# A change to a kernel

A Trainium2 kernel in raw Bass. Each change is traced through the code before it is run; then its result is given, and at the end why.

## The inputs

From the reference program:

~~~python
D_MODEL = 1024
BATCH = 1
SEQ = 256
DEPTH = 2
HEAD_DIM = 64
ROPE_THETA = 10000.0
EPS = 1e-6
SWA_WIDTH = D_MODEL // 2
SWA_Q_HEADS = SWA_WIDTH // HEAD_DIM
SWA_KV_HEADS = SWA_Q_HEADS // 4
SWA_GROUP = SWA_Q_HEADS // SWA_KV_HEADS
WINDOW = 128
BLOCK = 128
DIFF_V_DIM = 2 * HEAD_DIM
DIFF_WIDTH = D_MODEL - SWA_WIDTH
DIFF_HEADS = DIFF_WIDTH // DIFF_V_DIM
MIX_WIDTH = SWA_WIDTH + DIFF_WIDTH
COL_QA = SWA_Q_HEADS * HEAD_DIM
COL_KA = SWA_KV_HEADS * HEAD_DIM
COL_VA = SWA_KV_HEADS * HEAD_DIM
COL_QD = DIFF_HEADS * 2 * HEAD_DIM
COL_KD = DIFF_HEADS * 2 * HEAD_DIM
COL_VD = DIFF_HEADS * DIFF_V_DIM
IN_COLS = COL_QA + COL_KA + COL_VA + COL_QD + COL_KD + COL_VD
SPLITS = [COL_QA, COL_QA + COL_KA, COL_QA + COL_KA + COL_VA,
          COL_QA + COL_KA + COL_VA + COL_QD,
          COL_QA + COL_KA + COL_VA + COL_QD + COL_KD]
D_FF = 3584
N_EXPERTS = 8
TOP_K = 2
MOE_ROWS = 256
N_DENSE = (DEPTH + 1) // 2
N_MOE = DEPTH // 2
N_MOD = 6
def setup_inputs(seed: int = 0) -> dict:
    key = jax.random.key(seed)
    ks = jax.random.split(key, 24)
    f32 = jnp.float32
    nrm = lambda k, shape, s: jax.random.normal(k, shape, f32) * s
    D, F, E = D_MODEL, D_FF, N_EXPERTS
    return {
        "x": nrm(ks[0], (BATCH, SEQ, D), 1.0),
        "c": nrm(ks[1], (BATCH, D), 1.0),
        "positions": jnp.broadcast_to(jnp.arange(SEQ, dtype=jnp.int32)[None, :], (BATCH, SEQ)),
        "ada_w": nrm(ks[2], (DEPTH, D, N_MOD * D), D ** -0.5),
        "ada_b": nrm(ks[3], (DEPTH, N_MOD * D), 0.02),
        "norm_mix_g": 1.0 + nrm(ks[4], (DEPTH, D), 0.02),
        "norm_ffn_g": 1.0 + nrm(ks[5], (DEPTH, D), 0.02),
        "w_in": nrm(ks[6], (DEPTH, D, IN_COLS), D ** -0.5),
        "w_out": nrm(ks[7], (DEPTH, MIX_WIDTH, D), MIX_WIDTH ** -0.5),
        "sink": nrm(ks[8], (DEPTH, SWA_Q_HEADS), 0.5),
        "lam_q1": nrm(ks[9], (DEPTH, HEAD_DIM), 0.1),
        "lam_k1": nrm(ks[10], (DEPTH, HEAD_DIM), 0.1),
        "lam_q2": nrm(ks[11], (DEPTH, HEAD_DIM), 0.1),
        "lam_k2": nrm(ks[12], (DEPTH, HEAD_DIM), 0.1),
        "subln_g": 1.0 + nrm(ks[13], (DEPTH, DIFF_V_DIM), 0.02),
        "ffn_w_gate": nrm(ks[14], (N_DENSE, D, F), D ** -0.5),
        "ffn_w_up": nrm(ks[15], (N_DENSE, D, F), D ** -0.5),
        "ffn_w_down": nrm(ks[16], (N_DENSE, F, D), F ** -0.5),
        "router_w": nrm(ks[17], (N_MOE, D, E), D ** -0.5),
        "moe_w_gate": nrm(ks[18], (N_MOE, E, D, F), D ** -0.5),
        "moe_w_up": nrm(ks[19], (N_MOE, E, D, F), D ** -0.5),
        "moe_w_down": nrm(ks[20], (N_MOE, E, F, D), F ** -0.5),
        "final_g": 1.0 + nrm(ks[21], (D,), 0.02),
    }
def setup_inputs(seed=0):
    import zlib
    import numpy as np
    out = dict(_drawn_inputs(seed))
    spreads = {}
    factors = {'norm_mix_g': 2.72,
     'sink': 64.0,
     'lam_q1': 4.274,
     'lam_q2': 2.974,
     'subln_g': 3.343,
     'final_g': 7.581}
    for name, (base, spread) in spreads.items():
        noise = np.random.default_rng([zlib.crc32(name.encode()), seed]).standard_normal(out[name].shape)
        drawn = base * np.exp(spread * noise) if base else spread * noise
        out[name] = __import__('jax').numpy.asarray(drawn.astype(out[name].dtype))
    for name, factor in factors.items():
        out[name] = (out[name] * factor).astype(out[name].dtype)
    return out
~~~

## The kernel

This version passes the check below. Parts that the changes do not touch are left out, as marked.

~~~python
import math
from contextlib import ExitStack
import numpy as np
import concourse.bass as bass
from concourse import mybir
ALU = mybir.AluOpType
ACT = mybir.ActivationFunctionType
AX_X = mybir.AxisListType.X
F32 = mybir.dt.float32
F32R = mybir.dt.float32r
I32 = mybir.dt.int32
U32 = mybir.dt.uint32
P = 128
D = 1024
SEQ = 256
DEPTH = 2
NT = SEQ // P
KD = D // P
HEAD = 64
# ... lines 20 to 25 left out
D_FF = 3584
BLOCK = 512
NB = D_FF // BLOCK
HB = BLOCK // 2
N_EXP = 8
MAX_OVER = 3
N_SLOT = N_EXP + MAX_OVER
SCALE = HEAD ** -0.5
# ... lines 34 to 36 left out
CH = 4096
# ... lines 38 to 42 left out
RING = 3
# ... lines 44 to 47 left out
IN_PARTS, OUT_PARTS = 2 * IN_CHUNKS, 2 * OUT_CHUNKS
IN_BASE = [0, IN_PARTS + OUT_PARTS + NB * PARTS]
OUT_BASE = [b + IN_PARTS for b in IN_BASE]
FF_BASE = [b + OUT_PARTS for b in OUT_BASE]
UNITS = 16
SB = 896
NSB = D_FF // SB
HU = SB // 4
FT = SB // P
CHUNKS = 6
GU_WORDS = 2 * 2 * SB
DOWN_TILES = (4, 3)
ROPE_GROUPS = [[(0, 8, 0)], [(0, 2, 4), (256, 4, 6)], [(0, 8, 8)], [(0, 4, 12)], []]
V_GROUPS = [[], [(128, 128, 0)], [], [(256, 256, 128)], [(0, 256, 384)]]
# ... lines 62 to 67 stand in the diff
    return f * CHUNKS + (i - 1)
def tiles_of(n):
    return (1, 0) if n == 2 * DEPTH else (0, 1)
class Count:
    def __init__(self, sem):
        self.sem, self.n = sem, 0
    def mark(self, instruction):
        instruction.then_inc(self.sem, 1)
# ... lines 76 to 100 left out
def build(nc, x_in, c_in, positions, inv_freq, ada_w, ada_b, mix_g, ffn_g, w_in, w_out, sink,
# ... lines 102 to 104 left out
    with ExitStack() as ctx:
# ... lines 106 to 110 left out
        def place(name, shape, dtype, at=None):
            words = int(np.prod(shape[1:]))
            size = words * 4
            return nc.alloc_sbuf_tensor_at(name, shape, dtype, offset=region(size) if at is None else at)
        at_raw = region(RING * CH * 4)
        W = place("weights", [P, RING, CH], F32, at_raw)
        Hg = place("weights_hi", [P, 2, CH], F32R)
        Lg = place("weights_lo", [P, 2, CH], F32R)
        at = region(2 * CH * 4)
        Hd = place("down_hi", [P, CH], F32R, at)
        Ld = place("down_lo", [P, CH], F32R, at + CH * 4)
# ... lines 122 to 128 stand in the diff
        xn = place("xn", [P, NT, D], F32)
        hTh = place("hT_hi", [P, KD, SEQ], F32R)
        at_low = region(KD * SEQ * 4)
        hTl = place("hT_lo", [P, KD, SEQ], F32R, at_low)
        xsT = place("xsT", [P, KD, SEQ], F32, at_low)
        at = region(3 * 512 * 4)
        modrow = place("modrow", [P, 3, 512], F32, at)
        ysb = place("ysb", [P, D], F32, at)
        at = region(2 * D * 4)
        gate = place("gate", [P, 2, D], F32, at)
        xs_rows = place("xs_rows", [P, D], F32, at)
        fing = place("fing", [P, D], F32)
        at = at_work = region(17 * 1024)
# ... lines 142 to 156 left out
        aTh = place("actT_hi", [P, 2, 2, P], F32R, at + 4096)
        aTl = place("actT_lo", [P, 2, 2, P], F32R, at + 6144)
        m_sg = place("m_sg", [P, 4, HU], F32, at)
# ... lines 160 to 166 stand in the diff
        before = place("before", [P, P], F32)
        mask = place("mask", [P, NT, SEQ], F32)
        vcols = place("vcols", [P, 40], F32)
# ... lines 170 to 184 left out
        modc = place("modc", [P, DEPTH, 6, KD], F32)
        A = place("A", [P, DEPTH, 2, KD], F32)
# ... lines 187 to 210 left out
        w12 = place("w12", [P, 2, NT], F32)
# ... lines 212 to 215 left out
        rank = place("rank", [P, N_EXP + 1], F32)
# ... lines 217 to 220 left out
        dest_f = place("dest_f", [P, NT, 2], F32)
        dest = place("dest", [P, NT * 2], I32)
        sel = place("sel", [P, MAX_OVER, N_EXP], F32)
# ... lines 224 to 229 stand in the diff
        y_rows_flat = y_rows.rearrange("s p n -> (s p) n")
        assert top[0] <= nc.sbuf_usable_end, top[0]
        ps = ctx.enter_context(nc.psum_tensor("ps", [P, 8, 512], F32))
        def sem(name):
            return ctx.enter_context(nc.semaphore(name))
        w_loaded = [sem(f"w_loaded{i}") for i in range(RING)]
        rows_loaded, x_loaded = sem("rows_loaded"), sem("x_loaded")
        consts_loaded, late_loaded = sem("consts_loaded"), sem("late_loaded")
        bias_loaded, table_ready = sem("bias_loaded"), sem("table_ready")
        setup_done, vec_silu, vec_ps, vec_cols = sem("setup_done"), sem("vec_silu"), sem("vec_ps"), sem("vec_cols")
        arg_ready, sin_done, lam_dot, lam_exp = sem("arg_ready"), sem("sin_done"), sem("lam_dot"), sem("lam_exp")
        hi_done, lo_done, parts_used = sem("hi_done"), sem("lo_done"), sem("parts_used")
        ada_used, mod_ready, cols_ps, cols_ready = sem("ada_used"), sem("mod_ready"), sem("cols_ps"), sem("cols_ready")
        gates_ps, gates_ready = sem("gates_ps"), sem("gates_ready")
        sq_done, ms_done, rstd_done, xn_done = sem("sq_done"), sem("ms_done"), sem("rstd_done"), sem("xn_done")
        tr_ps, tr_copied, tr_hi, tr_lo = sem("tr_ps"), sem("tr_copied"), sem("tr_hi"), sem("tr_lo")
        proj_ps, rope_done = sem("proj_ps"), sem("rope_done")
        qkT_ps, qkT_even, qkT_odd = sem("qkT_ps"), sem("qkT_even"), sem("qkT_odd")
        s_ps, max_done, exp_done, probs_done = sem("s_ps"), sem("max_done"), sem("exp_done"), sem("probs_done")
        pt_ps, pt_done, o_ps, o_done = sem("pt_ps"), sem("pt_done"), sem("o_ps"), sem("o_done")
        dsq_done, dms_done, drstd_done, mix_done = sem("dsq_done"), sem("dms_done"), sem("drstd_done"), sem("mix_done")
        wo_ps, x_mixed = sem("wo_ps"), sem("x_mixed")
        gu_ps, silu_done, act_done = sem("gu_ps"), sem("silu_done"), sem("act_done")
        at_ps, at_hi, at_lo = sem("at_ps"), sem("at_hi"), sem("at_lo")
        x_ffn, tile_ps = sem("x_ffn"), sem("tile_ps")
        rw_hi, rw_lo, logit_ps, logits_copied = (
            sem("rw_hi"), sem("rw_lo"), sem("logit_ps"), sem("logits_copied"))
        gap_ready, gap_exp, chosen_ready, pos_ps = (
            sem("gap_ready"), sem("gap_exp"), sem("chosen_ready"), sem("pos_ps"))
        pick_ready, gather_ps, xs_ready = sem("pick_ready"), sem("gather_ps"), sem("xs_ready")
        slot_hi, slot_lo, moe_done = sem("slot_hi"), sem("slot_lo"), sem("moe_done")
        dve_step, out_ready, out_written = sem("dve_step"), sem("out_ready"), sem("out_written")
        m_loaded = [sem(f"m_loaded{i}") for i in range(CHUNKS)]
        m_hi, m_lo, m_used = sem("m_hi"), sem("m_lo"), sem("m_used")
        m_silu, m_act_done, m_at_ps = sem("m_silu"), sem("m_act_done"), sem("m_at_ps")
# ... lines 265 to 272 stand in the diff
                    for g in range(4)]
        row_loads = [
            (vecrows[0:KD, :], c_in[0].rearrange("(k p) -> k p", p=P)),
# ... lines 276 to 298 left out
        def gu_view(t):
            return t[:, 0:GU_WORDS].rearrange("p (k g n) -> p k g n", k=2, g=2)
        def words(i):
            return GU_WORDS if i < 4 else DOWN_TILES[i - 4] * D
# ... lines 303 to 324 left out
        def _(sp):
# ... lines 326 to 358 left out
            def dense():
                gate_v, up_v, down_v = dense_v
                with sp.Fori(0, NB) as j:
                    for c in range(2):
                        value = j * PARTS + (FF_BASE[0] - PARTS + 2 * c + 2)
                        sp.wait_ge(hi_done, value)
                        sp.wait_ge(lo_done, value)
                        dst = W[:, c, :].rearrange("p (k g n) -> p k g n", k=4, g=2)
                        for g, view in enumerate((gate_v, up_v)):
                            src = view[0, bass.ds(j, 1), :, 4 * c:4 * c + 4, :]
                            sp.dma_start(dst[:, :, g, :], src.rearrange("b p k n -> p (b k) n")).then_inc(
                                w_loaded[c], 16)
                    value = j * PARTS + FF_BASE[0]
                    sp.wait_ge(hi_done, value)
                    sp.wait_ge(lo_done, value)
                    src = down_v[0, bass.ds(j, 1), :, :, :]
                    sp.dma_start(W[:, 2, :].rearrange("p (k n) -> p k n", n=D),
                                 src.rearrange("b p k n -> p (b k) n")).then_inc(w_loaded[2], 16)
            def load_gate_up(e, sb, c):
                dst = gu_view(raw[c])
# ... lines 379 to 392 stand in the diff
                elif i == 2:
                    sp.wait_ge(hi_done, OUT_BASE[1] + 4)
                    sp.wait_ge(lo_done, OUT_BASE[1] + 4)
                elif i == 4:
                    sp.wait_ge(parts_used, OUT_BASE[1] + 2)
                else:
                    sp.wait_ge(parts_used, IN_BASE[1] + IN_PARTS)
            def slot(s, e, before, first=False):
                for n in range(NSB):
                    f = n if first else s * NSB + n
                    if n == 1:
                        sp.wait_ge(rows_put, 16 * 2 * NT)
                        if not first:
# ... lines 406 to 414 stand in the diff
                            sp.wait_ge(m_used, chunks_by(f - 1 if first else f + (-1), i))
# ... lines 416 to 429 stand in the diff
            mixer(0)
            sp.wait_ge(ada_used, ADA_CHUNKS + ADA_FIRST)
# ... lines 432 to 434 left out
            with sp.Fori(0, N_EXP - 1) as s:
                slot(s + 1, s + 1, s)
            sp.wait_ge(table_ready, 1)
            with sp.Fori(0, MAX_OVER) as o:
                used = sp.value_load(table[0:1, 1, bass.ds(o, 1)], min_val=0, max_val=1)
                with sp.If(used > 0):
                    prior = sp.value_load(table[0:1, 0, bass.ds(o, 1)], min_val=0, max_val=N_EXP - 1)
                    e = sp.value_load(table[0:1, 0, bass.ds(o + 1, 1)], min_val=0, max_val=N_EXP - 1)
                    slot(o + N_EXP, e, prior)
# ... lines 444 to 450 stand in the diff
            sp.wait_ge(out_written, 16 * NT)
        @block.gpsimd
        def _(pool):
            pool.memset(ident[:], 0.0).then_inc(setup_done, 1)
# ... lines 455 to 482 left out
            pool.wait_ge(rows_filled, 32)
            for t in range(NT):
                for r in range(2):
                    i = 2 * t + r
# ... lines 487 to 499 stand in the diff
            for t in range(NT):
                act.dma_start(x[:, t, :], x_in[0, t * P:t * P + P, :]).then_inc(x_loaded, 16)
            for dst, src in bias_loads(0, slice(0, 1)):
                act.dma_start(dst, src).then_inc(bias_loaded, 16)
            for dst, src in const_loads:
                act.dma_start(dst, src, allow_slow_non_contiguous=True).then_inc(consts_loaded, 16)
            act.wait_ge(rows_loaded, 16 * len(row_loads))
            act.activation(vecrows[0:KD, :], vecrows[0:KD, :], ACT.Silu).then_inc(vec_silu, 1)
            def high(q, wslot, hslot, off, n, loaded, freed):
                act.wait_ge(w_loaded[wslot], loaded)
                if not isinstance(freed, int) or freed > 0:
                    act.wait_ge(parts_used, freed)
                act.activation(halves(hslot)[0][:, off:off + n], W[:, wslot, off:off + n],
                               ACT.Copy).then_inc(hi_done, 1)
# ... lines 514 to 516 left out
            def square(n):
                done, first, step = ((x_loaded, 16 * NT, 0), (x_mixed, 3, 1), (x_ffn, 2, 2), (x_mixed, 7, 1),
# ... lines 519 to 534 left out
            def attention(layer):
# ... lines 536 to 539 left out
                for i in range(UNITS + 2):
# ... lines 541 to 547 left out
                    if i < UNITS:
# ... lines 549 to 552 left out
                        for h in range(2):
                            src = scores[:, par, h, :] if m < 4 else ps[:, 4 + 2 * par + h, 0:SEQ]
                            e = act.activation(E[:, par, h, :], src, ACT.Exp, bias=negm[:, q, h:h + 1],
                                               scale=SCALE, accum_out=sums[:, q, h:h + 1])
# ... lines 557 to 571 left out
            def dense():
# ... lines 573 to 601 left out
                    if not is_last:
                        part(b + 1, 3)
                one(0, False)
# ... lines 605 to 636 stand in the diff
            def slot(s, first=False):
                for n in range(NSB):
                    f = n if first else s * NSB + n
                    begins = first and n == 0
                    for i in range(3):
                        if not begins:
                            chunk_high(f, i, first)
# ... lines 644 to 648 left out
                    if n == NSB - 1:
                        affine(s + 2, 6)
                    if not begins:
                        chunk_high(f, 5, first)
                    act.wait_ge(m_used, chunks_by(f, 3))
                    act.activation(m_sg[:], ps[:, 2:6, 0:HU], ACT.Silu).then_inc(m_silu, 1)
                    if n == NSB - 1:
# ... lines 656 to 664 stand in the diff
            act.activation(cosF[:, :, 1, :], arg[:, 1], ACT.Sin).then_inc(sin_done, 1)
            act.activation(sinS[:, :, 1, :], arg[:, 0], ACT.Sin).then_inc(sin_done, 1)
            act.wait_ge(lam_dot, 1)
            act.activation(lame[:], lams[:], ACT.Exp).then_inc(lam_exp, 1)
            for layer in range(DEPTH):
# ... lines 670 to 673 left out
                for c in range(1, IN_CHUNKS):
                    straight("in", layer, c)
                    if not layer and c == 1:
                        for dst, src in bias_loads(0, slice(1, 3)):
                            act.dma_start(dst, src).then_inc(bias_loaded, 16)
                        act.dma_start(rw[:], router_w[0].rearrange("(k p) e -> p k e", p=P)).then_inc(late_loaded, 16)
                        act.dma_start(fing[:], final_g.partition_broadcast(P)).then_inc(late_loaded, 16)
                straight("out", layer, 0)
                if not layer:
                    act.wait_ge(cols_ps, 1)
                    act.wait_ge(bias_loaded, 128)
                    for dst, src in bias_loads(1, slice(0, 1)):
                        act.dma_start(dst, src).then_inc(bias_loaded, 16)
# ... lines 687 to 689 left out
                if not layer:
                    act.wait_ge(late_loaded, 32)
                    act.activation(rwh[:], rw[:], ACT.Copy).then_inc(rw_hi, 1)
                    act.wait_ge(cols_ps, 2)
                    for dst, src in bias_loads(1, slice(1, 3)):
                        act.dma_start(dst, src).then_inc(bias_loaded, 16)
                straight("out", layer, 1)
                act.wait_ge(parts_used, OUT_BASE[layer])
                if not layer:
# ... lines 699 to 721 stand in the diff
            act.wait_ge(table_ready, 1)
            with act.Fori(0, MAX_OVER) as o:
                used = act.value_load(table[0:1, 1, bass.ds(o, 1)], min_val=0, max_val=1)
                with act.If(used > 0):
                    slot(o + N_EXP)
            extra = act.value_load(table[0:1, 1, MAX_OVER:MAX_OVER + 1], min_val=0, max_val=MAX_OVER)
            last_down(extra + N_EXP)
            square(4)
        @block.vector
        def _(dve):
            step = Count(dve_step)
            def then(instruction):
                dve.wait_ge(dve_step, step.mark(instruction))
            def low(q, wslot, hslot, off, n):
                at = slice(off, off + n)
                hi, lo = halves(hslot)
# ... lines 738 to 743 left out
            def setup():
# ... lines 745 to 749 left out
                for which, quarter in ((0, 0.0), (1, 0.25)):
# ... lines 751 to 753 left out
                    src = ang[:]
                    for part in TWO_PI_PARTS:
                        then(dve.scalar_tensor_tensor(out=arg[:, which], in0=turns[:], scalar=-part, in1=src,
                                                      op0=ALU.mult, op1=ALU.add))
                        src = arg[:, which]
# ... lines 759 to 833 left out
            def rope(layer, c, t):
# ... lines 835 to 843 left out
                for col, heads, tile in ROPE_GROUPS[c]:
                    if last is not None:
                        then(last)
                    src = bank[:, col:col + heads * HEAD].rearrange("p (h a n) -> p h a n", h=heads, a=2)
# ... lines 848 to 866 left out
            def maxima(layer, i):
                u, par, q, m, t = UNITS * layer + i, i % 2, i % 4, pair(i), i // 8
                dve.wait_ge(s_ps, u + 1)
                raw = ps[:, 4 + 2 * par:6 + 2 * par, 0:SEQ]
# ... lines 871 to 940 left out
            def mixed(layer):
# ... lines 942 to 944 left out
                for c in range(OUT_CHUNKS):
                    for t in range(NT):
                        if t == 0:
                            dve.wait_ge(wo_ps, OUT_CHUNKS * layer + c + 1)
                        else:
                            dve.wait_ge(parts_used, OUT_BASE[layer] + 2 * c + 2)
                        cols = slice(512 * c, 512 * c + 512)
                        then(dve.tensor_tensor(tmp[:, t, :], ps[:, 4 + 2 * c + t, :], gate[:, 0, cols], ALU.mult))
                        dve.tensor_tensor(x[:, t, cols], x[:, t, cols], tmp[:, t, :], ALU.add).then_inc(x_mixed, 1)
                    if c == 0:
                        if not layer:
# ... lines 956 to 962 stand in the diff
                base, nu = FF_BASE[0], 4
                part = lambda b, i: low_part(base, b, i)
                def gated(b, i):
                    dve.wait_ge(silu_done, b * nu + (i + 1))
                    dve.tensor_tensor(act_sb[:, i % 2, :], sg[:, i % 2, :], ps[:, 4 + i % 2, HB:2 * HB],
                                      ALU.mult).then_inc(act_done, 1)
                def turned(b, i):
                    dve.wait_ge(at_hi, b * nu + (i + 1))
                    dve.tensor_tensor(aTl[:, i % 2, :, :],
                                      ps[:, 6 + i % 2, 0:2 * P].rearrange("p (k n) -> p k n", k=2),
                                      aTh[:, i % 2, :, :].bitcast(F32), ALU.subtract).then_inc(at_lo, 1)
# ... lines 974 to 992 left out
                    one(j + 1, False)
                one(NB - 1, True)
# ... lines 995 to 1001 stand in the diff
                                  maTh[:].bitcast(F32), ALU.subtract).then_inc(m_at_lo, 1)
            def gated_output(s, taken):
                dve.wait_ge(m_used, taken)
                dve.wait_ge(y_stored, s * 16 + 16)
                dve.tensor_tensor(ysb[:].rearrange("p (h n) -> p h n", h=2), ps[:, 0:2, :],
                                  gate[:, 1, :].rearrange("p (h n) -> p h n", h=2), ALU.mult).then_inc(y_ready, 1)
            def slot(s, first=False):
                for n in range(NSB):
                    f = n if first else s * NSB + n
                    begins = first and n == 0
# ... lines 1012 to 1019 left out
                    if not begins:
                        chunk_low(f, 4)
                        chunk_low(f, 5)
                    dve.wait_ge(m_silu, f + 1)
                    dve.tensor_tensor(m_act[:].rearrange("p (u n) -> p u n", u=4), m_sg[:], ps[:, 2:6, HU:2 * HU],
                                      ALU.mult).then_inc(m_act_done, 1)
                    if n == NSB - 1:
# ... lines 1027 to 1046 stand in the diff
                        dve.wait_ge(tile_ps, 1)
                    else:
                        dve.wait_ge(parts_used, FF_BASE[0] + NB * PARTS)
                    for h in range(2):
                        cols = slice(512 * h, 512 * h + 512)
                        then(dve.tensor_tensor(tmp[:, h, :], ps[:, 2 * t + h, :], gate[:, 1, cols], ALU.mult))
                        dve.tensor_tensor(x[:, t, cols], x[:, t, cols], tmp[:, h, :], ALU.add).then_inc(x_ffn, 1)
            def route():
# ... lines 1055 to 1105 left out
                dve.tensor_copy(dest[:], dest_f[:].rearrange("p t r -> p (t r)")).then_inc(dest_ready, 1)
                then(dve.memset(tabf[:], float(N_EXP - 1)))
                for o in range(MAX_OVER):
                    then(dve.scalar_tensor_tensor(out=sel[:, o, :], in0=rank[:, 0:N_EXP], scalar=float(o),
                                                  in1=over[:], op0=ALU.is_equal, op1=ALU.mult))
                    then(dve.tensor_tensor(sel[:, o, :], sel[:, o, :], iota_row[:, 0:N_EXP], ALU.mult))
                    dve.reduce_sum(tabf[:, 0, o + 1:o + 2], sel[:, o, :], AX_X)
# ... lines 1113 to 1118 stand in the diff
                                  ALU.subtract).then_inc(slot_lo, 1)
            columns()
# ... lines 1121 to 1123 left out
            for layer in range(DEPTH):
                first = [part[:-1] for part in straight_parts("in", layer, 0)]
# ... lines 1126 to 1150 left out
                split_transposed(3 * layer + 2, 1)
                if not layer:
                    dve.wait_ge(rw_hi, 1)
# ... lines 1154 to 1164 stand in the diff
            dve.wait_ge(table_ready, 1)
            with dve.Fori(0, MAX_OVER) as o:
                used = dve.value_load(table[0:1, 1, bass.ds(o, 1)], min_val=0, max_val=1)
                with dve.If(used > 0):
# ... lines 1169 to 1175 stand in the diff
        def _(pe):
            def ada_chunk(layer, n):
                slot, _, loaded = plan[("ada", layer, n)]
# ... lines 1179 to 1219 left out
            def project(kind, layer, c, split=None):
                parts = list(straight_parts(kind, layer, c))
                hslot, n = parts[0][2], parts[0][4] // 4
                hi, lo = (h[:, 0:KD * n].rearrange("p (k n) -> p k n", k=KD) for h in halves(hslot))
# ... lines 1224 to 1243 left out
            def attention(layer):
# ... lines 1245 to 1256 left out
                for i in range(UNITS + 3):
                    if i < UNITS:
# ... lines 1259 to 1261 left out
                        for h in range(2):
# ... lines 1263 to 1266 left out
                            rows = slice(HEAD * h, HEAD * h + HEAD)
# ... lines 1268 to 1294 left out
            def gate_up(i, ks, b, is_first):
                half, t = i // 2, i % 2
                tok = slice(t * P, t * P + P)
                cols = slice(half * HB, half * HB + HB)
# ... lines 1299 to 1315 left out
            def down(i, ns, b, is_first, is_last=False):
                half, t = i // 2, i % 2
# ... lines 1318 to 1322 left out
                for n in ns:
                    k = 2 * half + n
                    for h in range(2):
                        cols = slice(512 * h, 512 * h + 512)
# ... lines 1327 to 1349 left out
            def route():
# ... lines 1351 to 1365 left out
                pe.matmul(ps[:, 5, at[0]], before[:], chosen[:, 0, :], start=True, stop=True)
                for i, first in ((1, ones), (2, ones)):
                    pe.matmul(ps[:, 5, at[i]], first[:], chosen[:, 0, :], start=True, stop=False)
                    mm = pe.matmul(ps[:, 5, at[i]], (before if i == 1 else ones)[:], chosen[:, 1, :],
                                   start=False, stop=True)
                mm.then_inc(pos_ps, 1)
            def gather(n):
# ... lines 1373 to 1387 stand in the diff
                        k = 2 * c + kk
# ... lines 1389 to 1401 stand in the diff
                for k in range(KD):
                    mm = pe.transpose(ps[:, 6 + k // 4, (k % 4) * P:(k % 4) * P + P],
# ... lines 1404 to 1414 stand in the diff
                        expert_gate_up(f, c)
                    if not begins:
                        pe.wait_ge(m_at_hi, f)
                        pe.wait_ge(m_at_lo, f)
# ... lines 1419 to 1425 stand in the diff
                    for j in range(FT):
                        mm = pe.transpose(ps[:, 6 + j // 4, (j % 4) * P:(j % 4) * P + P], m_act[:, j * P:j * P + P],
                                          ident[:])
# ... lines 1429 to 1438 stand in the diff
            pe.wait_ge(vec_cols, 1)
            for layer in range(DEPTH):
                if not layer:
# ... lines 1442 to 1474 left out
            extra = pe.value_load(table[0:1, 1, MAX_OVER:MAX_OVER + 1], min_val=0, max_val=MAX_OVER)
# ... lines 1476 to 1494 left out
~~~

## The check

Each version is built for the chip and then run in the instruction-level simulator with its race detector on. The run must end, and the outputs must be finite and agree with the reference within bounds. A version can fail by a data race, a semaphore race, a deadlock, NaN or inf, wrong values, a read of memory that it has not written, or a refusal by the build. The simulator fills memory that was never written with NaN and refuses most reads of bytes that still belong to an earlier tile.

## Change 1, to the kernel above

~~~diff
--- before.py
+++ after.py
@@ -62,6 +62,8 @@
 QK_TILES = 14
 def pair(i):
     return (i + 4) % 8
+def high_of(f, i):
+    return (i + 2) % 3 if isinstance(f, int) and f == 0 else i % 3
 def chunks_by(f, i):
     if isinstance(f, int) and f == 0:
         return i + 1
@@ -122,7 +124,7 @@
         raw = [place(f"raw{i}", [P, CH], F32, at_raw + i * CH * 4) for i in range(CHUNKS)]
         raw_lo = [place(f"raw_lo{i}", [P, CH], F32R, at_raw + i * CH * 4) for i in range(CHUNKS)]
         raw_hi = [place(f"raw_hi{i}", [P, CH], F32R, at_raw + (CHUNKS + i) * CH * 4) for i in range(3)]
-        yg = place("y_rows", [P, 2, NT, D], F32, at_raw)
+        yg = place("y_rows", [P, 2, NT, D], F32, at_raw + 2 * CH * 4)
         qk = place("qk", [P, NT, QK_TILES * P], F32, at)
         qkT = place("qkT", [P, QK_TILES, SEQ], F32, at + NT * QK_TILES * P * 4)
         x = place("x", [P, NT, D], F32)
@@ -160,7 +162,8 @@
         m_act = place("m_act", [P, SB], F32, at + SB * 4)
         maTh = place("m_actT_hi", [P, FT, P], F32R, at + 2 * SB * 4)
         maTl = place("m_actT_lo", [P, FT, P], F32R, at + 3 * SB * 4)
-        pick = place("pick", [P, NT, P], F32, at + 4 * SB * 4)
+        at_pick = at + 4 * SB * 4
+        pick = place("pick", [P, NT, P], F32, at_pick)
         ident = place("ident", [P, P], F32)
         iota_row = place("iota_row", [P, P], F32)
         ones = place("ones", [P, P], F32)
@@ -224,6 +227,13 @@
         tabf = place("tabf", [P, 2, 4], F32)
         table = place("table", [P, 2, 4], I32)
         done_mark = place("done_mark", [P, 1], F32)
+        last_row = place("last_row", [P, 1], F32)
+        in_last = place("in_last", [P, NT * 2], F32)
+        w_before = place("w_before", [P, NT, 2], F32)
+        w_last = place("w_last", [P, NT, 2], F32)
+        row_last = place("row_last", [P, NT, 2], F32)
+        pickw = place("pickw", [P, NT, P], F32, at_pick)
+        pickT = place("pickT", [P, NT, P], F32, at_pick + NT * P * 4)
         x_rows = nc.dram_tensor("x_rows_of_slots", (N_SLOT + 1, P, D), F32, kind="Internal").ap()
         y_rows = nc.dram_tensor("y_rows_of_slots", (N_SLOT, P, D), F32, kind="Internal").ap()
         x_rows_flat = x_rows.rearrange("s p n -> (s p) n")
@@ -265,8 +275,10 @@
         m_at_hi, m_at_lo = sem("m_at_hi"), sem("m_at_lo")
         dest_ready, rows_filled, rows_put = sem("dest_ready"), sem("rows_filled"), sem("rows_put")
         rows_in, turned_ps = sem("rows_in"), sem("turned_ps")
-        y_ready, y_stored, y_last = sem("y_ready"), sem("y_stored"), sem("y_last")
-        y_got = [sem(f"y_got{t}") for t in range(NT)]
+        y_ready, y_stored, y_got = sem("y_ready"), sem("y_stored"), sem("y_got")
+        first_hi, first_lo, y_early = sem("first_hi"), sem("first_lo"), sem("y_early")
+        pick_last, turned_pick, pick_copied, last_ps = (
+            sem("pick_last"), sem("turned_pick"), sem("pick_copied"), sem("last_ps"))
         def bias_loads(layer, rounds):
             src = ada_b[layer].rearrange("(r g n) -> g r n", r=3, g=4)
             return [(modrow[32 * g:32 * g + 32, rounds, :], src[g][rounds].partition_broadcast(32))
@@ -379,14 +391,14 @@
                 for g, view in enumerate((moe_gate_v, moe_up_v)):
                     src = view[bass.ds(e, 1), sb, :, 2 * c:2 * c + 2, :]
                     sp.dma_start(dst[:, :, g, :], src.rearrange("a p k n -> p (a k) n")).then_inc(m_loaded[c], 16)
-            def load_down(e, sb, d):
+            def load_down(e, sb, d, i):
                 n = DOWN_TILES[d]
                 src = moe_down_v[bass.ds(e, 1), sb, :, 4 * d:4 * d + n, :]
-                sp.dma_start(raw[4 + d][:, 0:n * D].rearrange("p (j n) -> p j n", n=D),
-                             src.rearrange("a p j n -> p (a j) n")).then_inc(m_loaded[4 + d], 16)
-            def store_y(s, signal):
+                sp.dma_start(raw[i][:, 0:n * D].rearrange("p (j n) -> p j n", n=D),
+                             src.rearrange("a p j n -> p (a j) n")).then_inc(m_loaded[i], 16)
+            def store_y(s):
                 sp.wait_ge(y_ready, s + 1)
-                sp.dma_start(y_rows[bass.ds(s, 1)].rearrange("a p n -> p (a n)"), ysb[:]).then_inc(signal, 16)
+                sp.dma_start(y_rows[bass.ds(s, 1)].rearrange("a p n -> p (a n)"), ysb[:]).then_inc(y_stored, 16)
             def first_free(i):
                 if i < 2:
                     sp.wait_ge(ada_used, 2 * ADA_CHUNKS)
@@ -406,9 +418,7 @@
                             sp.wait_ge(turned_ps, s)
                         sp.dma_start(xs_rows[:], x_rows[bass.ds(s + 1, 1)].rearrange("a p n -> p (a n)")).then_inc(
                             rows_in, 16)
-                    for i in range(CHUNKS):
-                        if first and n == 0 and i >= 4:
-                            continue
+                    for i in (1, 0, 2, 3) if first and n == 0 else range(CHUNKS):
                         if first and n == (0 if i < 4 else 1):
                             first_free(i)
                         else:
@@ -416,14 +426,14 @@
                         if i < 4:
                             load_gate_up(e, n, i)
                         else:
-                            load_down(before if n == 0 else e, (n - 1) % NSB, i - 4)
+                            load_down(before if n == 0 else e, (n - 1) % NSB, i - 4, i)
                         if n == 2 and i == 1 and not first:
-                            store_y(s - 1, y_stored)
+                            store_y(s - 1)
             def last_down(slots, e):
                 f = slots * NSB
                 for d in range(2):
-                    sp.wait_ge(m_used, f * CHUNKS + (d - 3))
-                    load_down(e, NSB - 1, d)
+                    sp.wait_ge(m_used, f * CHUNKS + (d - 7))
+                    load_down(e, NSB - 1, d, d)
             for dst, src in row_loads:
                 sp.dma_start(dst, src).then_inc(rows_loaded, 16)
             ada([(0, n) for n in range(ADA_FIRST)])
@@ -444,7 +454,6 @@
             extra = sp.value_load(table[0:1, 1, MAX_OVER:MAX_OVER + 1], min_val=0, max_val=MAX_OVER)
             final = sp.value_load(table[0:1, 0, bass.ds(extra, 1)], min_val=0, max_val=N_EXP - 1)
             last_down(extra + N_EXP, final)
-            store_y(extra + (N_EXP - 1), y_last)
             for i, t in enumerate(tiles_of(2 * DEPTH)):
                 sp.wait_ge(out_ready, i + 1)
                 sp.dma_start(out[0, t * P:t * P + P, :], xn[:, t, :]).then_inc(out_written, 16)
@@ -487,13 +496,13 @@
                     pool.indirect_dma_start(
                         out=x_rows_flat, out_offset=bass.IndirectOffsetOnAxis(dest[:, i:i + 1].bitcast(U32), 0),
                         in_=xn[:, t, :], in_offset=None).then_inc(rows_put, 16)
-            pool.wait_ge(y_last, 16)
-            for t in tiles_of(2 * DEPTH):
+            pool.wait_ge(y_early, 1)
+            for t in range(NT):
                 for r in range(2):
                     i = 2 * t + r
                     pool.indirect_dma_start(
                         out=yg[:, r, t, :], out_offset=None, in_=y_rows_flat,
-                        in_offset=bass.IndirectOffsetOnAxis(dest[:, i:i + 1].bitcast(U32), 0)).then_inc(y_got[t], 16)
+                        in_offset=bass.IndirectOffsetOnAxis(dest[:, i:i + 1].bitcast(U32), 0)).then_inc(y_got, 16)
             norm(4)
         @block.scalar
         def _(act):
@@ -605,32 +614,41 @@
                 with act.Fori(0, NB - 2) as j:
                     one(j + 1, False)
                 one(NB - 1, True)
-            def chunk_high(f, i, first=False, taken=None):
+            def chunk_high(f, i, first=False):
                 act.wait_ge(m_loaded[i], f * 32 + 32 if i < 4 else f * 16)
-                if taken is not None:
-                    act.wait_ge(m_used, taken)
-                elif i >= 3:
+                if i >= 3:
                     act.wait_ge(m_used, chunks_by(f, i - 3))
                 elif not first or f > 1:
                     act.wait_ge(m_used, chunks_by(f - 1 if first else f + (-1), i + 3))
                 elif f == 1:
-                    act.wait_ge(m_used, chunks_by(0, 3))
+                    act.wait_ge(m_used, chunks_by(0, i + 1))
                 else:
-                    act.wait_ge(parts_used, OUT_BASE[1] + (4 if i else 2))
-                act.activation(raw_hi[i % 3][:, 0:words(i)], raw[i][:, 0:words(i)], ACT.Copy).then_inc(m_hi, 1)
+                    act.wait_ge(parts_used, OUT_BASE[1] + (2 if i == 1 else 4))
+                act.activation(raw_hi[high_of(f, i)][:, 0:words(i)], raw[i][:, 0:words(i)], ACT.Copy).then_inc(m_hi, 1)
             def act_turned(f):
                 act.wait_ge(m_at_ps, f)
                 act.activation(maTh[:], ps[:, 6:8, :].rearrange("p b (j n) -> p (b j) n", n=P)[:, 0:FT, :],
                                ACT.Copy).then_inc(m_at_hi, 1)
             def affine(n, bank):
-                if isinstance(n, int) and n == 1:
-                    act.wait_ge(gather_ps, 1)
-                else:
-                    act.wait_ge(turned_ps, n + (-1))
+                act.wait_ge(turned_ps, n + (-1))
                 for k in range(KD):
                     a = act.activation(xsT[:, k, P:], ps[:, bank + k // 4, (k % 4) * P:(k % 4) * P + P], ACT.Identity,
                                        bias=modc[:, 1, 3, k:k + 1], scale=A[:, 1, 1, k:k + 1])
                 a.then_inc(xs_ready, 1)
+            def first_input():
+                for half in range(2):
+                    act.wait_ge(gather_ps, half + 1)
+                    ks = slice(4 * half, 4 * half + 4)
+                    for k in range(4 * half, 4 * half + 4):
+                        a = act.activation(xsT[:, k, P:], ps[:, 6 + half, (k % 4) * P:(k % 4) * P + P], ACT.Identity,
+                                           bias=modc[:, 1, 3, k:k + 1], scale=A[:, 1, 1, k:k + 1])
+                    if half:
+                        a.then_inc(xs_ready, 1)
+                        act.wait_ge(xs_ready, 1)
+                    else:
+                        a.then_inc(first_hi, 1)
+                        act.wait_ge(first_hi, 1)
+                    act.activation(hTh[:, ks, 0:P], xsT[:, ks, P:], ACT.Copy).then_inc(slot_hi if half else first_hi, 1)
             def input_high(n):
                 act.wait_ge(xs_ready, n)
                 act.activation(hTh[:, :, 0:P], xsT[:, :, P:], ACT.Copy).then_inc(slot_hi, 1)
@@ -656,9 +674,16 @@
                         input_high(s + 2)
             def last_down(slots):
                 f = slots * NSB
-                act_turned(f)
                 for d in range(2):
-                    chunk_high(f, 4 + d, taken=f * CHUNKS + (d - 3))
+                    n = DOWN_TILES[d] * D
+                    act.wait_ge(m_loaded[d], f * 32 + 16)
+                    act.wait_ge(m_used, f * CHUNKS + (d - 4))
+                    act.activation(raw_hi[d][:, 0:n], raw[d][:, 0:n], ACT.Copy).then_inc(m_hi, 1)
+                    if d == 0:
+                        act_turned(f)
+                act.wait_ge(turned_pick, 1)
+                act.activation(pickT[:], ps[:, 2, 0:NT * P].rearrange("p (t n) -> p t n", t=NT),
+                               ACT.Copy).then_inc(pick_copied, 1)
             square(0)
             act.wait_ge(arg_ready, 1)
             act.activation(cosF[:, :, 0, :], arg[:, 1], ACT.Sin).then_inc(sin_done, 1)
@@ -699,23 +724,22 @@
                     for i in range(4):
                         high_part(FF_BASE[0], plan["dense"], 0, i)
                 else:
-                    chunk_high(0, 0, True)
+                    chunk_high(0, 1, True)
                 square(2 * layer + 1)
                 if layer:
-                    chunk_high(0, 1, True)
+                    chunk_high(0, 0, True)
                 split_transposed(3 * layer + 2)
                 if not layer:
                     act.dma_start(x_rows.rearrange("s p n -> p s n"),
                                   fing[:].unsqueeze(1).broadcast_to([P, N_SLOT + 1, D])).then_inc(rows_filled, 16)
-                    act.dma_start(y_rows[N_EXP:].rearrange("s p n -> p s n"),
-                                  fing[:].unsqueeze(1).broadcast_to([P, MAX_OVER, D])).then_inc(rows_filled, 16)
+                    act.dma_start(y_rows[N_EXP - 1:].rearrange("s p n -> p s n"),
+                                  fing[:].unsqueeze(1).broadcast_to([P, MAX_OVER + 1, D])).then_inc(rows_filled, 16)
                     dense()
                 else:
                     chunk_high(0, 2, True)
                     act.wait_ge(gap_ready, 1)
                     act.activation(edl[:], dlt[:], ACT.Exp).then_inc(gap_exp, 1)
-            affine(1, 2)
-            input_high(1)
+            first_input()
             slot(0, True)
             with act.Fori(0, N_EXP - 1) as s:
                 slot(s + 1)
@@ -956,7 +980,7 @@
                             low_part(FF_BASE[0], 0, 2)
                             low_part(FF_BASE[0], 0, 3)
                         else:
-                            chunk_low(0, 0)
+                            chunk_low(0, 1, 1)
             def low_part(base, b, i):
                 low(b * PARTS + (base + i), i // 2, i // 2, (i % 2) * PART, PART)
             def dense():
@@ -995,7 +1019,7 @@
             def chunk_low(f, i, done=None):
                 dve.wait_ge(m_hi, chunks_by(f, i) if done is None else done)
                 dve.tensor_tensor(raw_lo[i][:, 0:words(i)], raw[i][:, 0:words(i)],
-                                  raw_hi[i % 3][:, 0:words(i)].bitcast(F32), ALU.subtract).then_inc(m_lo, 1)
+                                  raw_hi[high_of(f, i)][:, 0:words(i)].bitcast(F32), ALU.subtract).then_inc(m_lo, 1)
             def act_turned(f):
                 dve.wait_ge(m_at_hi, f)
                 dve.tensor_tensor(maTl[:], ps[:, 6:8, :].rearrange("p b (j n) -> p (b j) n", n=P)[:, 0:FT, :],
@@ -1027,20 +1051,31 @@
                         input_low(s + 2)
             def last_down(slots):
                 f = slots * NSB
-                act_turned(f)
+                dve.wait_ge(y_stored, slots * 16)
+                dve.tensor_copy(done_mark[:], last_row[:]).then_inc(y_early, 1)
                 for d in range(2):
-                    chunk_low(f, 4 + d, f * CHUNKS + (d - 1))
+                    n = DOWN_TILES[d] * D
+                    dve.wait_ge(m_hi, f * CHUNKS + (d - 1))
+                    dve.tensor_tensor(raw_lo[d][:, 0:n], raw[d][:, 0:n], raw_hi[d][:, 0:n].bitcast(F32),
+                                      ALU.subtract).then_inc(m_lo, 1)
+                    if d == 0:
+                        act_turned(f)
+                earlier_slots()
                 gated_output(slots + (-1), f * CHUNKS)
-            def combine():
-                for t in tiles_of(2 * DEPTH):
-                    dve.wait_ge(y_got[t], 32)
+            def earlier_slots():
+                dve.wait_ge(y_got, 16 * 2 * NT)
+                for t in range(NT):
                     for r in range(2):
-                        i = dve.scalar_tensor_tensor(out=x[:, t, :], in0=yg[:, r, t, :], scalar=w12[:, r, t:t + 1],
-                                                     in1=x[:, t, :], op0=ALU.mult, op1=ALU.add)
-                        if r:
-                            i.then_inc(moe_done, 1)
-                        else:
-                            then(i)
+                        then(dve.scalar_tensor_tensor(out=x[:, t, :], in0=yg[:, r, t, :], scalar=w_before[:, t, r:r + 1],
+                                                      in1=x[:, t, :], op0=ALU.mult, op1=ALU.add))
+            def last_slot():
+                for i in range(4):
+                    t, h = tiles_of(2 * DEPTH)[i // 2], i % 2
+                    cols = slice(512 * h, 512 * h + 512)
+                    dve.wait_ge(last_ps, i + 1)
+                    a = dve.tensor_tensor(x[:, t, cols], x[:, t, cols], ps[:, 2 + i, :], ALU.add)
+                    if h:
+                        a.then_inc(moe_done, 1)
             def dense_out():
                 for t in range(NT):
                     if t == 0:
@@ -1113,6 +1148,32 @@
                     dve.tensor_scalar(tabf[:, 1, o:o + 1], rank[:, N_EXP:N_EXP + 1], float(o), None, ALU.is_gt)
                 then(dve.tensor_copy(tabf[:, 1, MAX_OVER:MAX_OVER + 1], rank[:, N_EXP:N_EXP + 1]))
                 dve.tensor_copy(table[:], tabf[:]).then_inc(table_ready, 1)
+            def split_weights():
+                rows = dest_f[:].rearrange("p t r -> p (t r)")
+                then(dve.tensor_scalar(last_row[:], rank[:, N_EXP:N_EXP + 1], float(N_EXP - 1), float(P),
+                                       ALU.add, ALU.mult))
+                then(dve.tensor_scalar(row_last[:].rearrange("p t r -> p (t r)"), rows, last_row[:, 0:1], None,
+                                       ALU.subtract))
+                then(dve.tensor_scalar(in_last[:], row_last[:].rearrange("p t r -> p (t r)"), -0.5, None, ALU.is_gt))
+                then(dve.tensor_tensor(w_last[:], in_last[:].rearrange("p (t r) -> p t r", t=NT),
+                                       w12[:].rearrange("p r t -> p t r"), ALU.mult))
+                then(dve.tensor_tensor(w_before[:], w12[:].rearrange("p r t -> p t r"), w_last[:], ALU.subtract))
+                for r in range(2):
+                    for t in range(NT):
+                        i = dve.tensor_scalar((pickw if r == 0 else pickT)[:, t, :], iota_row[:],
+                                              row_last[:, t, r:r + 1], w_last[:, t, r:r + 1],
+                                              ALU.is_equal, ALU.mult)
+                then(i)
+                dve.tensor_tensor(pickw[:], pickw[:], pickT[:], ALU.add).then_inc(pick_last, 1)
+            def first_input():
+                for half in range(2):
+                    ks = slice(4 * half, 4 * half + 4)
+                    if half:
+                        dve.wait_ge(slot_hi, 1)
+                    else:
+                        dve.wait_ge(first_hi, 2)
+                    dve.tensor_tensor(hTl[:, ks, 0:P], xsT[:, ks, P:], hTh[:, ks, 0:P].bitcast(F32),
+                                      ALU.subtract).then_inc(slot_lo if half else first_lo, 1)
             def input_low(n):
                 dve.wait_ge(slot_hi, n)
                 dve.tensor_tensor(hTl[:, :, 0:P], xsT[:, :, P:], hTh[:, :, 0:P].bitcast(F32),
@@ -1154,11 +1215,12 @@
                     dve.tensor_tensor(rwl[:], rw[:], rwh[:].bitcast(F32), ALU.subtract).then_inc(rw_lo, 1)
                     dense()
                 else:
-                    chunk_low(0, 1)
                     route()
             dve.memset(done_mark[:], 0.0).then_inc(y_stored, 16)
-            input_low(1)
+            chunk_low(0, 0, 2)
+            first_input()
             chunk_low(0, 2)
+            split_weights()
             slot(0, True)
             with dve.Fori(0, N_EXP - 1) as s:
                 slot(s + 1)
@@ -1169,7 +1231,7 @@
                     slot(o + N_EXP)
             extra = dve.value_load(table[0:1, 1, MAX_OVER:MAX_OVER + 1], min_val=0, max_val=MAX_OVER)
             last_down(extra + N_EXP)
-            combine()
+            last_slot()
             dve.wait_ge(late_loaded, 32)
             normalise(4)
         @block.tensor
@@ -1373,15 +1435,16 @@
                 pe.wait_ge(pick_ready, n)
                 for k in range(KD):
                     for t in range(NT):
-                        mm = pe.matmul(ps[:, 2 + k // 4, (k % 4) * P:(k % 4) * P + P], xn[:, t, k * P:k * P + P],
+                        mm = pe.matmul(ps[:, 6 + k // 4, (k % 4) * P:(k % 4) * P + P], xn[:, t, k * P:k * P + P],
                                        pick[:, t, :], start=(t == 0), stop=(t == NT - 1))
-                mm.then_inc(gather_ps, 1)
+                    if k % 4 == 3:
+                        mm.then_inc(gather_ps, 1)
             def wait_chunk(value):
                 pe.wait_ge(m_hi, value)
                 pe.wait_ge(m_lo, value)
             def expert_gate_up(f, c):
-                wait_chunk(chunks_by(f, c))
-                hi, lo = gu_view(raw_hi[c % 3]), gu_view(raw_lo[c])
+                wait_chunk(2 if isinstance(f, int) and f == 0 and c == 0 else chunks_by(f, c))
+                hi, lo = gu_view(raw_hi[high_of(f, c)]), gu_view(raw_lo[c])
                 for u in range(4):
                     cols = slice(u * HU, u * HU + HU)
                     for kk in range(2):
@@ -1389,13 +1452,13 @@
                         mm = three(ps[:, 2 + u, 0:2 * HU].rearrange("p (g n) -> p g n", g=2), hTh[:, k, 0:P],
                                    hTl[:, k, 0:P], hi[:, kk, :, cols], lo[:, kk, :, cols], k == 0, k == KD - 1)
                 mm.then_inc(m_used, 1)
-            def expert_down(d, ready, starts):
+            def expert_down(d, ready, starts, h_slot, l_slot):
                 wait_chunk(ready)
                 for j in range(DOWN_TILES[d]):
                     for h in range(2):
                         cols = slice(D * j + 512 * h, D * j + 512 * h + 512)
                         mm = three(ps[:, h, :], maTh[:, 4 * d + j, :], maTl[:, 4 * d + j, :],
-                                   raw_hi[1 + d][:, cols], raw_lo[4 + d][:, cols], starts and d == 0 and j == 0, False)
+                                   raw_hi[h_slot][:, cols], raw_lo[l_slot][:, cols], starts and d == 0 and j == 0, False)
                 mm.then_inc(m_used, 1)
             def turn_rows(s):
                 pe.wait_ge(rows_in, s * 16 + 16)
@@ -1404,11 +1467,16 @@
                                       xs_rows[:, k * P:k * P + P], ident[:])
                 mm.then_inc(turned_ps, 1)
             def slot(s, first=False):
-                pe.wait_ge(slot_lo, s + 1)
+                if not first:
+                    pe.wait_ge(slot_lo, s + 1)
                 for n in range(NSB):
                     f = n if first else s * NSB + n
                     begins = first and n == 0
                     for c in range(4):
+                        if begins and c == 0:
+                            pe.wait_ge(first_lo, 1)
+                        if begins and c == 2:
+                            pe.wait_ge(slot_lo, 1)
                         if n == NSB - 1 and c == 2:
                             pe.wait_ge(m_at_lo, f)
                             turn_rows(s)
@@ -1419,7 +1487,7 @@
                         if n == 1 and not first:
                             pe.wait_ge(y_ready, s)
                         for d in range(2):
-                            expert_down(d, chunks_by(f, 4 + d), n == 1)
+                            expert_down(d, chunks_by(f, 4 + d), n == 1, 1 + d, 4 + d)
                     pe.wait_ge(m_act_done, f + 1)
                     if n == NSB - 1:
                         pe.wait_ge(xs_ready, s + 2)
@@ -1429,10 +1497,20 @@
                     mm.then_inc(m_at_ps, 1)
             def last_down(slots):
                 f = slots * NSB
+                pe.wait_ge(pick_last, 1)
+                for t in range(NT):
+                    mm = pe.transpose(ps[:, 2, t * P:t * P + P], pickw[:, t, :], ident[:])
+                mm.then_inc(turned_pick, 1)
                 pe.wait_ge(m_at_hi, f)
                 pe.wait_ge(m_at_lo, f)
                 for d in range(2):
-                    expert_down(d, f * CHUNKS + (d - 1), False)
+                    expert_down(d, f * CHUNKS + (d - 1), False, d, d)
+                pe.wait_ge(pick_copied, 1)
+                pe.wait_ge(y_ready, slots)
+                for i in range(4):
+                    t, h = tiles_of(2 * DEPTH)[i // 2], i % 2
+                    pe.matmul(ps[:, 2 + i, :], pickT[:, t, :], ysb[:, 512 * h:512 * h + 512],
+                              start=True, stop=True).then_inc(last_ps, 1)
             pe.wait_ge(setup_done, SETUP)
             pe.wait_ge(vec_silu, 1)
             pe.transpose(ps[:, 3, 0:40], vecrows[:], ident[0:40, 0:40]).then_inc(vec_ps, 1)
~~~

### Trace

1. Hunks in order.
- `high_of`: for f = 0, chunk i goes to `raw_hi[(i+2)%3]`.
- `yg` moves onto `raw[2]`; `at_pick` is named; new tensors `last_row`, `in_last`, `w_before`, `w_last`, `row_last`, `pickw` (over `pick`), `pickT`.
- Semaphores: one `y_got`; new `first_hi`, `first_lo`, `y_early`, `pick_last`, `turned_pick`, `pick_copied`, `last_ps`.
- SP: first loads in order 1,0,2,3; `last_down` loads into `raw[0]`, `raw[1]` at `m_used` f·6+d−7; the last `store_y` is dropped.
- Pool: gathers into `yg` after `y_early`.
- ACT: new `chunk_high` waits, `first_input` on banks 6 and 7, new `last_down`, fill of `y_rows[7:]`.
- DVE: `chunk_low` order, `last_down`, `earlier_slots`, `last_slot`, `split_weights`, `first_input`.
- PE: gather into banks 6 and 7, slot arguments, `last_down` with a transpose into bank 2 and matmuls into banks 2 to 5.

2. Counting. `chunks_by(0,i)` = i+1, otherwise 6f+i−1. Superblock 0 has 4 chunks, so chunk i of f is the (6f+i−1)-th increment of `m_used`. With no overflow slot, slots = 8 and f = 32 in `last_down`. Superblock 31 gives chunks 0 to 5 the values 185 to 190; its down chunks 4 and 5 are 189 and 190.

3. SP `last_down`. d = 0 waits `m_used` ≥ 185 (chunk 0 of f = 31 used) and writes `raw[0]`. d = 1 waits 186 and writes `raw[1]`. Both match the last readers. `m_loaded[0]` stands at 32·32 = 1024 after superblock 31, and ACT waits `f * 32 + 16` = 1040, met only by this load. One DMA is in flight on that semaphore, so the wait is sound.

4. ACT `last_down`. `raw_hi[0]` was last used by chunk 3 (value 188) and the wait is 192+0−4 = 188. `raw_hi[1]` was last used by chunk 4 (189) and the wait is 189. `m_hi` then reaches 191 and 192, which equal `f * CHUNKS + (d - 1)` on DVE and PE. `gated_output` waits `m_used` ≥ 192, the second last down. These counts agree.

5. First superblock highs. Chunks 0,1,2,3 map to `raw_hi` 2,0,1,2. For f = 1, chunk 0 writes `raw_hi[0]`, last read by chunk 1 of f = 0; the wait `chunks_by(0, i + 1)` = 2 covers it. Chunk 1 waits 3 and chunk 2 waits 4, each its predecessor. Chunk 3 of f = 0 rewrites `raw_hi[2]` after `chunks_by(0, 0)` = 1. ACT issues chunk 1 then chunk 0, so `m_hi` = 1 means chunk 1, matching `chunk_low(0, 1, 1)` and `chunk_low(0, 0, 2)`. PE waits 2 for both c = 0 and c = 1. The placement of `raw_hi` against `Hg`, `Lg` and `Hd` depends on left-out region code; the `parts_used` value 2 stays with `raw_hi[0]`, as before.

6. `first_input`. Half 0: ACT waits `gather_ps` ≥ 1, reads bank 6, waits `first_hi` ≥ 1, writes `hTh[:, 0:4]` and brings `first_hi` to 2. DVE waits 2 and writes `hTl[:, 0:4, 0:P]`. PE waits `first_lo` before c = 0 (k = 0,1; c = 1 uses k = 2,3) and `slot_lo` ≥ 1 before c = 2. PE writes bank 7 while ACT reads bank 6, a different bank. DVE writes columns 0:P of the region shared with `xsT` while ACT writes columns P onward, which are disjoint bytes.

7. Is the gather into `yg` early enough to hit live data? `yg` is 2·2·1024 = 4096 words, exactly `raw[2]`. DVE raises `y_early` in `last_down`, after its slot code has waited `m_silu` ≥ 32, which ACT raises after `m_used` ≥ `chunks_by(31, 3)` = 188. Chunk 2 (187) is therefore consumed. `y_stored` starts at 16 from the memset, and stores of slots 0 to 6 add 112, giving 128 = `slots * 16`. Slot 7 is never stored, but `y_rows[N_EXP - 1:]` is filled with `fing`, and Pool waited `rows_filled` ≥ 32. The gathered rows are finite and `w_before` is zero for them. DVE waits the full 64 on `y_got`, so the shared semaphore has no partial wait.

8. `split_weights`. `pickw` overwrites `pick`, which PE's gather reads. DVE reaches it after `first_input` waited `slot_hi` ≥ 1, behind `gather_ps` ≥ 2, the last gather matmul. The four `tensor_scalar` writes go to disjoint slices, and `then(i)` precedes the add. The Trainium skill (PSUM — Partial Sum Buffer) states that the VectorE queue is strict FIFO, which leaves the wait on the last of the four as the ordering of the others. `last_row` = (extra+7)·128, the first row of the final slot. Whether `pickT` at `at_pick + 1024` fits the 17·1024 region depends on left-out offsets; from `at` it ends at 14336+2048 = 16384 bytes.

9. PE `last_down`, bank 2. The transpose follows the last `m_act` transposes, which waited `m_act_done` ≥ 32, the last DVE read of banks 2 to 5. ACT copies bank 2 after `turned_pick`, and PE rewrites it after `pick_copied`. `ysb` is read after `y_ready` ≥ 8. Each final matmul has 512 columns in its own bank, and DVE reads bank 2+i after `last_ps` ≥ i+1. The values: `pickT[:, t, :]` is [slot row, token], so the product gives the weight times `ysb` per token, as intended.

10. `last_slot` on DVE, neighbours. i = 0 writes `x[:, 1, 0:512]` and has no increment: `if h: a.then_inc(moe_done, 1)`. i = 1 writes `x[:, 1, 512:1024]` and raises `moe_done`. Is the unmarked write ordered before ACT's `square(4)` reads the tile? The marked instruction follows it on the same FIFO queue and touches other bytes; that is the same ordering that step 8 needs. The Trainium skill (VectorE: DVE Perf Modes) warns that a same-engine read after write needs a semaphore or an intervening instruction. The reads of `x` in `last_slot` follow `earlier_slots`, where every write passes through `then`. `normalise(4)` is left out, so its waits cannot be checked. `moe_done` still rises twice, tile 1 first.

11. `done_mark`. The copy from `last_row` follows the memset, and it waits `y_stored`, which that memset raised. `last_row` was written under `then`.

12. Deadlock. DVE waits `y_got`, which depends on Pool and `y_early`, raised earlier. ACT's `act_turned(32)` needs `m_at_ps` ≥ 32, which PE raises before `last_down`. ACT's second high needs only `m_used` ≥ 189, from slot code. The last `store_y(6)` is issued at n = 2 of slot 7, ahead of SP's `last_down`. No cycle appears.

13. Banks 6 and 7 in the gather. PE waits `pick_ready`, raised by DVE in `route`, which follows DVE's `split_transposed`. The banks that routine reads are left out. The first `m_act` transposes into banks 6 and 7 follow `slot_lo` ≥ 1, after ACT's last read there.

14. Weighing. No printed line shows a fault that is certain on every schedule. The riskiest new access is the gather into `yg` over `raw[2]`, closed by `pool.wait_ge(y_early, 1)` through the chain in step 7. Next is the unmarked half write in `last_slot`, which rests on queue order. The forecast is a pass, with a data race as the leading alternative.

Verdict before the run: it passes the check (chance of passing: 66 in 100).

### Result

The version passed the check.

## Why change 1 passed

A near version failed with a data race:

~~~text
PsumBankConflict: PSUM bank conflict (core 0): PE WRITE(ps) and the earlier Activation READ(ps) both use PSUM bank 3, partitions 0-31, and nothing orders them: the earlier instruction is Activation instruction #351 and engine PE is only synchronized with Activation instructions through #347.
Prior Instruction I-1670 : ACT Activation out=[dt.float32@xsT_76_set+1920:[[2048, 128], [1, 128]]] in=[dt.float32@ps_set+1920:[[4096, 128], [1, 128]], dt.float32@modc_125_set+79:[[96, 128], [1, 1]], dt.float32@A_126_set+31:[[32, 128], [1, 1]], 0] func=ActivationFunctionType.Identity  update:S[xs_ready]++1
[cut]
~~~

From that version to this one:

~~~diff
--- before.py
+++ after.py
@@ -277,5 +277,5 @@
         rows_in, turned_ps = sem("rows_in"), sem("turned_ps")
         y_ready, y_stored, y_got = sem("y_ready"), sem("y_stored"), sem("y_got")
-        first_hi, first_lo = sem("first_hi"), sem("first_lo")
+        first_hi, first_lo, y_early = sem("first_hi"), sem("first_lo"), sem("y_early")
         pick_last, turned_pick, pick_copied, last_ps = (
             sem("pick_last"), sem("turned_pick"), sem("pick_copied"), sem("last_ps"))
@@ -497,7 +497,5 @@
                         out=x_rows_flat, out_offset=bass.IndirectOffsetOnAxis(dest[:, i:i + 1].bitcast(U32), 0),
                         in_=xn[:, t, :], in_offset=None).then_inc(rows_put, 16)
-            pool.wait_ge(table_ready, 1)
-            extra = pool.value_load(table[0:1, 1, MAX_OVER:MAX_OVER + 1], min_val=0, max_val=MAX_OVER)
-            pool.wait_ge(y_stored, extra * 16 + 16 * N_EXP)
+            pool.wait_ge(y_early, 1)
             for t in range(NT):
                 for r in range(2):
@@ -643,5 +641,5 @@
                     ks = slice(4 * half, 4 * half + 4)
                     for k in range(4 * half, 4 * half + 4):
-                        a = act.activation(xsT[:, k, P:], ps[:, 2 + half, (k % 4) * P:(k % 4) * P + P], ACT.Identity,
+                        a = act.activation(xsT[:, k, P:], ps[:, 6 + half, (k % 4) * P:(k % 4) * P + P], ACT.Identity,
                                            bias=modc[:, 1, 3, k:k + 1], scale=A[:, 1, 1, k:k + 1])
                     if half:
@@ -1054,4 +1052,6 @@
             def last_down(slots):
                 f = slots * NSB
+                dve.wait_ge(y_stored, slots * 16)
+                dve.tensor_copy(done_mark[:], last_row[:]).then_inc(y_early, 1)
                 for d in range(2):
                     n = DOWN_TILES[d] * D
@@ -1436,5 +1436,5 @@
                 for k in range(KD):
                     for t in range(NT):
-                        mm = pe.matmul(ps[:, 2 + k // 4, (k % 4) * P:(k % 4) * P + P], xn[:, t, k * P:k * P + P],
+                        mm = pe.matmul(ps[:, 6 + k // 4, (k % 4) * P:(k % 4) * P + P], xn[:, t, k * P:k * P + P],
                                        pick[:, t, :], start=(t == 0), stop=(t == NT - 1))
                     if k % 4 == 3:
~~~

The exposed place is the start of slot 0. The change drops `pe.wait_ge(slot_lo, s + 1)` for the first slot and starts c = 0, apart from the weight waits in `wait_chunk`, after `pe.wait_ge(first_lo, 1)` alone. That wait follows ACT's half 0 only. Chunk 0 of `expert_gate_up` writes `ps[:, 2 + u, 0:2 * HU]` for u = 0 to 3, banks 2 to 5, while ACT may still be in half 1.

In the near version ACT read `ps[:, 2 + half, ...]`, so half 1 read bank 3. The message names that read: `ps_set+1920` is 3·512 + 384, k = 7, with `xs_ready` as its update. The PE write is likely u = 1 of chunk 0; the printed part does not name it. The kernel before the change also gathered into banks 2 and 3, protected by the `slot_lo` wait at the head of `slot`.

This version holds through `ps[:, 6 + k // 4, ...]` in `gather` and `ps[:, 6 + half, ...]` in `first_input`. Banks 6 and 7 are next written by the `m_act` transposes, behind `pe.wait_ge(slot_lo, 1)` at c = 2.

The rule comes from the Trainium skill (PSUM — Partial Sum Buffer), and the message agrees: two engines on one bank and quadrant need a semaphore between them. On a chip: not run.

The trace in hindsight. The forecast was right, but ranked the gather into `yg` riskiest; the near run failed on PSUM banks. Steps 6 and 13 show ACT reading banks 6 and 7 and the later transposes behind `slot_lo`, yet never set chunk 0's writes to banks 2 to 5 after `first_lo` against ACT's half 1. Step 12 was wrong that ACT's second high needs only `m_used` ≥ 189: it also waits `m_loaded[1]` ≥ 1040, which SP's load meets after `m_used` ≥ 186, so the finding of no cycle stands. Steps 5, 8 and 13 rested on left-out offsets and lines, step 10 on the left-out waits of `square(4)` and `normalise(4)`, and step 7's `y_stored` total assumed no overflow slot. The pass settles those doubts, and the unmarked h = 0 write in `last_slot`, for the simulator on these inputs only.

To carry over. When a change splits one wait into halves so that PE starts after the first half, list every PSUM bank PE writes after the early wait and compare it with the banks the other engine still reads in the second half.
